# A change to a kernel

A Trainium2 kernel in Tile for eight cores. Each change is traced through the code before it is run; then its result is given, and at the end why.

## The inputs

From the reference program:

~~~python
D_MODEL = 1024
BATCH = 1
SEQ = 512
DEPTH = 1
CHUNK = 64
N_MIXERS = 2
N_GDN_LAYERS = (DEPTH + N_MIXERS - 1) // N_MIXERS
N_SB_LAYERS = DEPTH // N_MIXERS
GDN_HEAD_DIM = 128
GDN_QK_HEADS = D_MODEL // GDN_HEAD_DIM
GDN_V_HEADS = 2 * GDN_QK_HEADS
GDN_KEY_DIM = GDN_QK_HEADS * GDN_HEAD_DIM
GDN_VAL_DIM = GDN_V_HEADS * GDN_HEAD_DIM
GDN_CONV_DIM = 2 * GDN_KEY_DIM + GDN_VAL_DIM
GDN_IN_DIM = GDN_CONV_DIM + GDN_VAL_DIM + 2 * GDN_V_HEADS
CONV_WIDTH = 4
SB_HEAD_DIM = 64
SB_HEADS = D_MODEL // SB_HEAD_DIM
Q_BLOCK = 128
FFN_HIDDEN = -(-(8 * D_MODEL) // (3 * 256)) * 256
EPS = 1e-6
kernel_name = "hybrid_gdn_stickbreaking_trunk"
_drawn_inputs = setup_float32
def setup_float32(seed: int = 0) -> dict:
    key = jax.random.key(0)
    ks = jax.random.split(key, 20)
    nrm = jax.random.normal
    f32 = jnp.float32
    x = nrm(ks[0], (BATCH, SEQ, D_MODEL), f32)
    gdn_w_in = nrm(ks[1], (N_GDN_LAYERS, D_MODEL, GDN_IN_DIM), f32) * D_MODEL ** -0.5
    gdn_conv_w = nrm(ks[2], (N_GDN_LAYERS, GDN_CONV_DIM, CONV_WIDTH), f32) * CONV_WIDTH ** -0.5
    gdn_a_log = jnp.log(jax.random.uniform(ks[3], (N_GDN_LAYERS, GDN_V_HEADS), f32, 1.0, 16.0))
    dt = jnp.exp(jax.random.uniform(ks[4], (N_GDN_LAYERS, GDN_V_HEADS), f32,
                                    math.log(1e-3), math.log(1e-1)))
    gdn_dt_bias = dt + jnp.log(-jnp.expm1(-dt))
    gdn_norm_w = 1.0 + 0.02 * nrm(ks[5], (N_GDN_LAYERS, GDN_HEAD_DIM), f32)
    gdn_w_out = nrm(ks[6], (N_GDN_LAYERS, GDN_VAL_DIM, D_MODEL), f32) * GDN_VAL_DIM ** -0.5
    sb_w_qkv = nrm(ks[7], (N_SB_LAYERS, D_MODEL, 3 * D_MODEL), f32) * D_MODEL ** -0.5
    sb_w_o = nrm(ks[8], (N_SB_LAYERS, D_MODEL, D_MODEL), f32) * D_MODEL ** -0.5
    mix_norm_w = 1.0 + 0.02 * nrm(ks[9], (DEPTH, D_MODEL), f32)
    ffn_norm_w = 1.0 + 0.02 * nrm(ks[10], (DEPTH, D_MODEL), f32)
    ffn_w_gate = nrm(ks[11], (DEPTH, D_MODEL, FFN_HIDDEN), f32) * D_MODEL ** -0.5
    ffn_w_up = nrm(ks[12], (DEPTH, D_MODEL, FFN_HIDDEN), f32) * D_MODEL ** -0.5
    ffn_w_down = nrm(ks[13], (DEPTH, FFN_HIDDEN, D_MODEL), f32) * FFN_HIDDEN ** -0.5
    final_norm_w = 1.0 + 0.02 * nrm(ks[14], (D_MODEL,), f32)
    return {"x": x, "gdn_w_in": gdn_w_in, "gdn_conv_w": gdn_conv_w, "gdn_a_log": gdn_a_log,
            "gdn_dt_bias": gdn_dt_bias, "gdn_norm_w": gdn_norm_w, "gdn_w_out": gdn_w_out,
            "sb_w_qkv": sb_w_qkv, "sb_w_o": sb_w_o, "mix_norm_w": mix_norm_w,
            "ffn_norm_w": ffn_norm_w, "ffn_w_gate": ffn_w_gate, "ffn_w_up": ffn_w_up,
            "ffn_w_down": ffn_w_down, "final_norm_w": final_norm_w}
def setup_float32(seed=0):
    import zlib
    import numpy as np
    out = dict(_drawn_inputs(seed))
    spreads = {}
    factors = {'gdn_norm_w': 4.45, 'mix_norm_w': 2.993, 'ffn_norm_w': 4.415, 'final_norm_w': 2.871}
    for name, (base, spread) in spreads.items():
        noise = np.random.default_rng([zlib.crc32(name.encode()), seed]).standard_normal(out[name].shape)
        drawn = base * np.exp(spread * noise) if base else spread * noise
        out[name] = __import__('jax').numpy.asarray(drawn.astype(out[name].dtype))
    for name, factor in factors.items():
        out[name] = (out[name] * factor).astype(out[name].dtype)
    return out
def setup_inputs():
    return {k: jnp.asarray(v).astype(jnp.bfloat16) for k, v in setup_float32(0).items()}
~~~

## The kernel

This version passes the check below. Parts that the changes do not touch are left out, as marked.

~~~python
from concourse import mybir, masks
import concourse.bass as bass
from concourse.kernels.custom_comms import mesh
AF = mybir.ActivationFunctionType
ALU = mybir.AluOpType
BF = mybir.dt.bfloat16
F32 = mybir.dt.float32
G8 = [list(range(8))]
EPS = 1e-6
ALL = ("core_a", "core_b", "hbm")
def input_shard_spec():
    return {
# ... lines 13 to 16 left out
def bc(ap, axis, n):
    a = ap.unsqueeze(axis)
    shp = list(a.shape)
    shp[axis] = n
    return a.broadcast_to(shp)
def kernel(tc, ins, outs):
    nc = tc.nc
# ... lines 24 to 30 stand in the diff
                return sb.tile(shape, dt, name=name, tag=tag)
            return sb.tile(shape, dt, name=name)
        def bank(name, dt=F32, shape=None, tag="t"):
            return pp.tile(shape or [128, 512], dt, name=name, tag=tag, bufs={"t": 4, "f": 3, "s": 1}[tag])
# ... lines 35 to 44 stand in the diff
        wz = tl([128, 8, 256], BF, "wz", "wz")
        wba = tl([128, 8, 4], BF, "wba")
        cw = tl([128, 4, 4], BF, "cw")
# ... lines 48 to 56 stand in the diff
        nc.sync.dma_start(wba[:, :, 2:4], w_in[:, :, bass.ds(pid * 2 + 6160, 2)])
        nc.sync.dma_start(dt_b[:], ins["gdn_dt_bias"][0:1, bass.ds(pid * 2, 2)].partition_broadcast(128))
        nc.sync.dma_start(al_b[:], ins["gdn_a_log"][0:1, bass.ds(pid * 2, 2)].partition_broadcast(128))
        nc.sync.dma_start(wq[:], w_in[:, :, bass.ds(pid * 128, 128)])
        nc.sync.dma_start(cw[:, 0, :], cv[bass.ds(pid * 128, 128), :])
# ... lines 62 to 67 stand in the diff
        for i in range(4):
            nc.sync.dma_start(wo[:, 4 * i : 4 * i + 4, :], ins["gdn_w_out"][0, 512 * i : 512 * i + 512, :].rearrange("(k p) n -> p k n", p=128))
        wg = tl([128, 8, 352], BF, "wg")
        wu = tl([128, 8, 352], BF, "wu")
        wd = tl([128, 3, 1024], BF, "wd")
        nc.sync.dma_start(wg[:], ins["ffn_w_gate"][0].rearrange("(k p) n -> p k n", p=128))
        nc.sync.dma_start(wu[:], ins["ffn_w_up"][0].rearrange("(k p) n -> p k n", p=128))
        nc.sync.dma_start(wd[:, 0:2, :], ins["ffn_w_down"][0, 0:256, :].rearrange("(k p) n -> p k n", p=128))
        nc.sync.dma_start(wd[0:96, 2, :], ins["ffn_w_down"][0, 256:352, :])
        HS = [slice(0, 64), slice(64, 128)]
        E = mybir.EngineType
        v42 = lambda t: t.rearrange("p (n h) -> p n h", h=2)
        idb = tl([128, 128], BF, "idb")
        id32 = tl([128, 128], F32, "id32")
        mhalf = tl([128, 8], F32, "mhalf")
        U32 = tl([128, 128], F32, "U32")
        Ub = tl([128, 128], BF, "Ub")
        BD32 = tl([128, 128], F32, "BD32")
        Lb = tl([128, 128], BF, "Lb")
        half32 = tl([128, 2, 128], F32, "half32")
# ... lines 88 to 92 left out
        warm = tl([128, 512], BF, "warm")
        nw = tl([128, 28], F32, "nw")
        hT = tl([128, 8, 512], BF, "hT", "big0")
        ssx = tl([128, 4], F32, "ssx")
        rx = tl([128, 4], F32, "rx")
        dg = tl([128, 4, 4, 128], BF, "dg")
        pj = tl([128, 4, 515], BF, "pj")
        rb = tl([128, 512], F32, "rb")
        psm = bank("psm", tag="s")
        pba = psm[:, 0:16].rearrange("p (n c) -> p n c", c=4)
        pst = psm[:, 32:64]
        def mkdg(eng, g):
            eng.tensor_tensor(dg[:, g], bc(idb[:], 1, 4), bc(cw[:, g, :], 2, 128), ALU.mult)
# ... lines 106 to 121 left out
        with tc.manual_schedule(engines={E.PE, E.Activation, E.DVE, E.Pool}):
# ... lines 123 to 140 left out
            pnw = bank("pnw", BF, [128, 28], "f")
# ... lines 142 to 170 left out
            P.memset(half32[:], 0.0)
            P.memset(half32[0:64, 0, :], 1.0)
            P.memset(half32[64:128, 1, :], 1.0)
# ... lines 174 to 178 left out
                P.affine_select(out=mi[hs], in_=mi[hs], compare_op=ALU.is_ge, fill=-30000.0, base=0, pattern=[[1, 64]], channel_multiplier=-1)
            xtr(2)
# ... lines 181 to 187 stand in the diff
            V.tensor_copy(rxh[:, 0:3], rx[:, 0:3])
            V.tensor_tensor(rxl[:, 0:3], rx[:, 0:3], rxh[:, 0:3], ALU.subtract)
# ... lines 190 to 193 left out
            for hs in HS:
                P.tensor_copy(L64[hs], Lb[hs, hs])
                P.tensor_copy(U64[hs], Ub[hs, hs])
            for k in range(4, 8):
                xev(S, 1, k)
# ... lines 199 to 205 stand in the diff
                cs = slice(hf * 256, hf * 256 + 256)
                for k in range(8):
                    T.matmul(pk_[:, cs], wk[:, k, :], hT[:, k, cs], start=(k == 0), stop=(k == 7))
            def baproj(hf):
                for n in (2 * hf, 2 * hf + 1):
                    for k in range(8):
                        T.matmul(pba[:, n, :], hT[:, k, n * 128 : (n + 1) * 128], wba[:, k, :], start=(k == 0), stop=(k == 7))
            def rbmm(ns):
                for n in ns:
                    T.matmul(prb[:, n * 128 : (n + 1) * 128], rxh[:, n : n + 1].broadcast_to([128, 128]), idb[:], start=True, stop=False)
# ... lines 216 to 223 stand in the diff
            V.tensor_tensor(u[:, 0], pba[:, :, 2:4], bc(rx[:], 2, 2), ALU.mult)
            V.scalar_tensor_tensor(u[:, 1], pba[:, :, 0:2], -1.0, bc(rx[:], 2, 2), ALU.mult, ALU.mult)
            V.tensor_tensor(u[:, 0], u[:, 0], bc(dt_b[:], 1, 4), ALU.add)
# ... lines 227 to 229 left out
            for hf in range(2):
                cs = slice(hf * 256, hf * 256 + 256)
                S.activation(rb[:, cs], prb[:, cs], AF.Copy)
                V.tensor_tensor(pj[:, 1, 3 + hf * 256 : 259 + hf * 256], pk_[:, cs], rb[:, cs], ALU.mult)
# ... lines 234 to 245 left out
            gU = tl([128, 8, 64], BF, "gU")
            st = tl([128, 7, 8], F32, "st")
# ... lines 248 to 257 left out
            bq = bank("pq")
            for k in range(4):
                T.matmul(bq[:], wq[:, k, :], hT[:, k, :], start=(k == 0), stop=False)
            for hf in range(2):
                cs = slice(hf * 256, hf * 256 + 256)
                for j in range(4):
                    T.matmul(pck[:, cs], dg[:, 1, j, :], pj[:, 1, hf * 256 + j : hf * 256 + j + 256], start=(j == 0), stop=(j == 3))
            pEs = bank("pEs", F32, [128, 8, 64])
            T.matmul(pEs[:], idb[:], bc(ms[:], 1, 8), start=True, stop=False)
            pEi = bank("pEi", F32, [128, 8, 64])
            T.matmul(pEi[:], idb[:], bc(mi[:], 1, 8), start=True, stop=False)
# ... lines 269 to 281 stand in the diff
            nb = tl([128, 8], F32, "nb")
            nbb = tl([128, 8], BF, "nbb")
            pKK = bank("pKK", F32, [128, 4, 64], "f")
            psk = psm[:, 96:100]
            rk2 = tl([128, 4], F32, "rk2")
            rk = tl([128, 4], F32, "rk")
            Ns = [tl([128, 4, 64], BF, f"N{i}") for i in range(2)]
            S.activation(nb[:], st[:, 5], AF.Exp)
            S.activation(kth[:, c0], pck[:, c0], AF.Tanh, scale=0.5)
            S.activation(kth[:, c1], pck[:, c1], AF.Tanh, scale=0.5)
            S.activation(Es[:], pEs[:], AF.Exp)
            V.tensor_scalar(nbb[:], nb[:], -1.0, None, ALU.mult)
            V.scalar_tensor_tensor(kT[:, c0], kth[:, c0], 1.0, pck[:, c0], ALU.add, ALU.mult)
            V.scalar_tensor_tensor(kT[:, c1], kth[:, c1], 1.0, pck[:, c1], ALU.add, ALU.mult)
            V.tensor_tensor(sqk[:, c0], kT[:, c0], kT[:, c0], ALU.mult)
            S.activation(sqk[:, c1], kT[:, c1], AF.Square)
            bv = [bank("pv0", tag="f"), None]
# ... lines 299 to 305 stand in the diff
                    T.matmul(pKK[HS[c], n, :], ks, ks, start=True, stop=True)
            for n in range(4):
                T.matmul(psk[:, n : n + 1], sqk[:, n * 128 : (n + 1) * 128], ones[:, 0:1], start=True, stop=True)
# ... lines 309 to 315 stand in the diff
            def mkN(i):
                for n in (2 * i, 2 * i + 1):
                    V.scalar_tensor_tensor(Ns[i][:, 2 * (n % 2) : 2 * (n % 2) + 2, :], bc(pKK[:, n, :], 1, 2), rk2[:, n : n + 1], Es2[:, n], ALU.mult, ALU.mult)
            mkN(0)
# ... lines 320 to 354 stand in the diff
                        T.matmul(out[HS[c], m, :], lhsT[HS[c], m, :], rhs[HS[c], m, :], start=start, stop=(start or m == 3))
            def pb(name, dt=F32):
                return bank(name, dt, [128, 4, 64])
            D = [dict(N=Ns[i]) for i in range(2)]
            kd = tl([128, 8, 128], BF, "kd")
            kbn = tl([128, 8, 128], BF, "kbn")
            def tstep(name, f, eng, add=None):
                def run():
                    ps_ = []
                    for i in range(2):
                        p = pb("p" + name)
                        f(p, D[i])
                        ps_.append(p)
                    for i in range(2):
                        t = tl([128, 4, 64], BF, f"{name}_{i}")
                        if add == "I":
# ... lines 371 to 386 stand in the diff
                    for nm in ("N16", "T1", "N16T", "NT", "B32T", "B64T"):
# ... lines 388 to 405 stand in the diff
            BT = tl([128, 8, 64], BF, "BT")
            def mmw(p, lhsT, rhs, i, start=True):
# ... lines 408 to 410 left out
            def w1(i):
                p = bank("pW1", F32, [128, 4, 128])
                mmw(p, D[i]["T5"], kd, i)
                S.activation(W1[:, 4 * i : 4 * i + 2, :], p[:, 0:2], AF.Copy)
                V.tensor_copy(W1[:, 4 * i + 2 : 4 * i + 4, :], p[:, 2:4])
            def w2(i):
                p = pb("pW2")
                mmw(p, D[i]["T5"], ATf, i)
                S.activation(W2[:, 4 * i : 4 * i + 4, :], p[:], AF.Copy)
            def gt(i):
                p = bank("pGT", F32, [128, 4, 128])
                T.matmul(p[:], idb[:], W1[:, 4 * i : 4 * i + 4, :], start=True, stop=False)
                mmw(p, D[i]["X2"], W1, i, start=False)
                S.activation(GT[:, 4 * i : 4 * i + 2, :], p[:, 0:2], AF.Copy)
                V.tensor_copy(GT[:, 4 * i + 2 : 4 * i + 4, :], p[:, 2:4])
            def bt(i):
                p = pb("pBT")
                mmw(p, D[i]["X2"], W2, i)
# ... lines 429 to 447 stand in the diff
            ATf = AT[:].rearrange("p n h j -> p (n h) j")
            sqq = tl([128, 512], BF, "sqq")
            s2 = tl([128, 4], F32, "s2")
            sq = tl([128, 4], F32, "sq")
            vsc = tl([128, 8], BF, "vsc")
            vh = tl([128, 4, 2, 128], BF, "vh")
            vb = tl([128, 8, 128], BF, "vb")
            sz = tl([128, 4, 256], BF, "sz")
            B = {}
            def u_qconv():
                B["pcq"] = p = bank("pcq", tag="f")
                for j in range(4):
                    T.matmul(p[:], dg[:, 0, j, :], pj[:, 0, j : j + 512], start=(j == 0), stop=(j == 3))
            def e_qconv():
                S.activation(qT[:], B["pcq"][:], AF.Silu)
            def u_qk():
                B["pQK"] = p = bank("pQK", F32, [128, 4, 64], "f")
                for n in range(4):
                    for c in range(2):
                        cs = slice(n * 128 + c * 64, n * 128 + c * 64 + 64)
                        T.matmul(p[HS[c], n, :], kT[:, cs], qT[:, cs], start=True, stop=True)
# ... lines 469 to 478 stand in the diff
            def e_psq():
                V.tensor_scalar(s2[:], psm[:, 128:132], EPS, 16384.0, ALU.add, ALU.mult)
# ... lines 481 to 538 stand in the diff
                c_()
                pend()
# ... lines 541 to 545 left out
            def op_M(i, c, eng):
                p = bank("pMT", F32, [128, 4, 128])
                for m in range(4):
                    T.matmul(p[:, m, :], kbn[HS[c], 4 * i + m, :], GT[HS[c], 4 * i + m, :], start=True, stop=True)
                o_ = MT[:, c, 4 * i : 4 * i + 4, :]
                if eng is V:
                    V.tensor_copy(o_, p[:])
                else:
                    S.activation(o_, p[:], AF.Copy)
            def op_Q(i, c):
                p = bank("pQT", F32, [128, 4, 64], "f")
                for m in range(4):
                    mm_ = 4 * i + m
                    T.matmul(p[:, m, :], qr[HS[c], mm_ // 2, :], dE[HS[c], mm_, :], start=True, stop=False)
                    T.matmul(p[:, m, :], kbn[HS[c], mm_, :], BT[HS[c], mm_, :], start=False, stop=True)
                S.activation(QT[:, c, 4 * i : 4 * i + 4, :], p[:], AF.Copy)
# ... lines 562 to 566 left out
            orr = tl([128, 8], F32, "orr")
# ... lines 568 to 575 left out
            def chain(ch):
                n, c = ch // 2, ch % 2
                hist.append(list(Ss))
                if ch == 7:
                    return
                p = GV[ch]
                if ch > 0:
                    for h in range(2):
                        T.matmul(p[:, h, :], MT[:, c, 2 * n + h, :], Ss[h][:], start=False, stop=(h == 1))
                for h in range(2):
                    m = 2 * n + h
                    Sn = sb.tile([128, 128], BF, name=f"S{h}_{ch}")
                    if ch > 0:
                        V.scalar_tensor_tensor(Sn[:], Ss[h][:], ex[:, 2 + c, m : m + 1], p[:, h, :], ALU.mult, ALU.add)
                    else:
                        V.tensor_copy(Sn[:], p[:, h, :])
                    Ss[h] = Sn
# ... lines 593 to 599 stand in the diff
                for c in range(2):
                    if n == 0 and c == 0:
                        continue
                    for h in range(2):
                        T.matmul(po[HS[c], h, :], QT[:, c, 2 * n + h, :], hist[2 * n + c][h][:], start=False, stop=(h == 1))
            def outa(n):
                po = B["po", n]
                for h in range(2):
                    m = 2 * n + h
                    jk = sb.tile([128, 128], BF, name="jk", bufs=2)
                    S.activation(jk[:], po[:, h, :], AF.Square, accum_out=oss[:, m : m + 1])
# ... lines 611 to 617 stand in the diff
                    m = 2 * n + h
                    V.scalar_tensor_tensor(og[:, m, :], po[:, h, :], orr[:, m : m + 1], sz[:, n, h * 128 : h * 128 + 128], ALU.mult, ALU.mult)
            def outc(n):
                p = bank("poT", BF, [128, 2, 128])
# ... lines 622 to 678 stand in the diff
        P.memset(epsb[:], EPS)
        with tc.manual_schedule(engines={E.PE, E.Activation, E.DVE}):
            pxo = bank("pxo", BF, [128, 8, 64], "f")
            for k in range(8):
                T.transpose(pxo[:, k, :], xo[:, k * 128 : (k + 1) * 128], idb[0:64, 0:64])
            xoT = tl([128, 8, 64], BF, "xoT")
            S.activation(xoT[:], pxo[:], AF.Copy)
# ... lines 686 to 714 left out
        with tc.collective(replica_groups=G8, shared_outs=[t[:] for t in h2A] + [rA[:]], sems=5) as cc:
            incs = []
            for j in range(4):
                incs.append(cc.remote_dma_broadcast_einops(h2A[j][:], h2[j][:], remote_sem=cc.sems[j], repeat="R p c t -> S p R c t"))
            incs.append(cc.remote_dma_broadcast_einops(rA[:], rr[:], remote_sem=cc.sems[4], repeat="R p t -> S p R t"))
# ... lines 720 to 723 left out
        yb = [tl([128, 2, 512], BF, f"yb_{j}", f"xt{j}") for j in range(4)]
        yA = [tl([128, 8, 2, 64], BF, f"yA_{j}", ("wk", "wq", None, None)[j]) for j in range(4)]
        rbf = tl([128, 512], BF, "rbf")
        rAf = rA[:].rearrange("p r t -> p (r t)")
        with tc.manual_schedule(engines={E.PE, E.Activation, E.DVE}):
            grp = []
            for i in range(3):
                for w in (wg, wu):
                    grp.append((i, w, bank("pgu", tag="t" if i < 2 else "f")))
            def gmm(i, w, p, ks):
                n = 128 if i < 2 else 96
                for k in ks:
                    T.matmul(p[0:n, :].rearrange("p (r t) -> p r t", t=64), w[:, k, i * 128 : i * 128 + n], h2A[k // 2][:, :, k % 2, :], start=(k == 0), stop=(k == 7))
# ... lines 737 to 763 stand in the diff
                incs.append(cc.remote_dma_broadcast_einops(yA[j][:], yb[j][:], remote_sem=cc.sems[j], rearrange="R p c (S t) -> S p R c t"))
            for j in range(4):
                cc.wait_inc(cc.sems[j], incs[j], acquire=[yA[j][:]])
        yo = [tl([128, 256], BF, f"yo_{j}") for j in range(2)]
        yO = [tl([128, 8, 256], BF, f"yO_{j}", ("wv", "wz")[j]) for j in range(2)]
        y2 = tl([128, 8, 64], BF, "y2")
        rc = tl([128, 1], F32, "rc")
# ... lines 771 to 777 stand in the diff
                    T.matmul(p2[:], idb[:], yA[j][:, r], start=(r == 0), stop=(r == 7))
# ... lines 779 to 789 stand in the diff
            S.activation(yo[1][:], pf_[1][:].rearrange("p a b -> p (a b)"), AF.Copy, scale=rc[:, 0:1])
        with tc.collective(replica_groups=G8, shared_outs=[t[:] for t in yO], sems=2) as cc:
            incs = []
            for j in range(2):
                incs.append(cc.remote_dma_broadcast_einops(yO[j][:], yo[j][:], remote_sem=cc.sems[j], repeat="R p f -> S p R f"))
# ... lines 795 to 797 left out
        for j in range(2):
            fs = slice(256 * j, 256 * j + 256)
            nc.sync.dma_start(ov[0][:, :, fs], yO[j][0:64])
            nc.scalar.dma_start(ov[1][:, :, fs], yO[j][64:128])
~~~

## The check

Each version is built for the chip and then run in the instruction-level simulator with its race detector on. The run must end, and the outputs must be finite and agree with the reference within bounds. A version can fail by a data race, a semaphore race, a deadlock, NaN or inf, wrong values, a read of memory that it has not written, or a refusal by the build. The simulator fills memory that was never written with NaN and refuses most reads of bytes that still belong to an earlier tile. Tile gives a tile its slot at its first write; tiles of one tag take their slots in the order in which the code first writes them, while other ready work may be reordered; a deadlock over slots is found when the kernel is built. The race detector takes semaphore waits and drains, with what follows from them, as order. Queue order serves between TensorE's matmuls and transposes, except in the row-tile case below; on another engine it does not order a compute instruction's write after an earlier compute instruction's read, whatever the distance. It also counts as data races, when nothing orders them, two engines on one PSUM bank and 32-partition quadrant, reads included; two matmuls from different row tiles of one tiling mode into one bank and quadrant; and two Pool instructions in which different Q7 cores both read or both write the same 16 partitions, the cores being counted from each operand's start partition. A wait on an engine's compute instruction covers its earlier compute instructions. Most reads of SBUF or PSUM bytes last written under another tensor's name are refused, padding included.

## Change 1, to the kernel above

~~~diff
--- before.py
+++ after.py
@@ -24,7 +24,6 @@
     V, S, P, T = nc.vector, nc.scalar, nc.gpsimd, nc.tensor
     x = ins["x"][0]
     w_in = ins["gdn_w_in"][0].rearrange("(k p) n -> p k n", p=128)
-    pid = nc.sync.partition_id()
     with tc.sbuf_pool(name="sb", bufs=1) as sb, tc.psum_pool(name="ps", bufs=8) as pp:
         def tl(shape, dt, name, tag=None):
             if tag:
@@ -35,10 +34,11 @@
         xt = [tl([128, 1024], BF, f"xt{n}", f"xt{n}") for n in range(4)]
         nrm = tl([17, 128], BF, "nrm")
         mxn = tl([8, 128], BF, "mxn")
-        for n in range(4):
-            nc.sync.dma_start(xt[n][:], x[n * 128 : (n + 1) * 128, :])
-            if n == 0:
-                nc.sync.dma_start(mxn[:], ins["mix_norm_w"][0].rearrange("(k p) -> k p", p=128))
+        nc.sync.dma_start(xt[0][:], x[0:128, :])
+        nc.sync.dma_start(mxn[:], ins["mix_norm_w"][0].rearrange("(k p) -> k p", p=128))
+        for n in range(1, 4):
+            nc.scalar.dma_start(xt[n][:], x[n * 128 : (n + 1) * 128, :])
+        pid = nc.sync.partition_id()
         wk = tl([128, 8, 128], BF, "wk", "wk")
         wq = tl([128, 8, 128], BF, "wq", "wq")
         wv = tl([128, 8, 256], BF, "wv", "wv")
@@ -48,9 +48,6 @@
         dt_b = tl([128, 2], BF, "dt_b")
         al_b = tl([128, 2], BF, "al_b")
         cv = ins["gdn_conv_w"][0]
-        nc.sync.dma_start(nrm[0:8, :], ins["ffn_norm_w"][0].rearrange("(k p) -> k p", p=128))
-        nc.sync.dma_start(nrm[8:16, :], ins["final_norm_w"].rearrange("(k p) -> k p", p=128))
-        nc.sync.dma_start(nrm[16:17, :], ins["gdn_norm_w"][0:1, :])
         nc.sync.dma_start(wk[:], w_in[:, :, bass.ds(pid * 128 + 1024, 128)])
         nc.sync.dma_start(cw[:, 1, :], cv[bass.ds(pid * 128 + 1024, 128), :])
         nc.sync.dma_start(wba[:, :, 0:2], w_in[:, :, bass.ds(pid * 2 + 6144, 2)])
@@ -62,6 +59,9 @@
         nc.sync.dma_start(wv[:], w_in[:, :, bass.ds(pid * 256 + 2048, 256)])
         nc.sync.dma_start(cw[:, 2:4, :], cv[bass.ds(pid * 256 + 2048, 256), :].rearrange("(v p) j -> p v j", p=128))
         nc.sync.dma_start(wz[:], w_in[:, :, bass.ds(pid * 256 + 4096, 256)])
+        nc.sync.dma_start(nrm[0:8, :], ins["ffn_norm_w"][0].rearrange("(k p) -> k p", p=128))
+        nc.sync.dma_start(nrm[8:16, :], ins["final_norm_w"].rearrange("(k p) -> k p", p=128))
+        nc.sync.dma_start(nrm[16:17, :], ins["gdn_norm_w"][0:1, :])
         xo = tl([64, 1024], BF, "xo")
         nc.sync.dma_start(xo[:], x[bass.ds(pid * 64, 64), :])
         wo = tl([128, 16, 1024], BF, "wo")
@@ -181,7 +181,6 @@
             xtr(3)
             xsq(2)
             xr(2)
-            T.transpose(pnw[:, 0:17], nrm[:], idb[0:17, 0:17])
             dummy(2)
             for k in range(4):
                 xev(V, 1, k)
@@ -199,7 +198,6 @@
             V.tensor_copy(rxh[:, 3:4], rx[:, 3:4])
             V.tensor_tensor(rxl[:, 3:4], rx[:, 3:4], rxh[:, 3:4], ALU.subtract)
             mkdg(V, 1)
-            V.tensor_copy(nw[:, 0:17], pnw[:, 0:17])
             pk_ = bank("pprojk", tag="f")
             prb = bank("prb", tag="f")
             def kproj(hf):
@@ -216,8 +214,8 @@
                     T.matmul(prb[:, n * 128 : (n + 1) * 128], rxl[:, n : n + 1].broadcast_to([128, 128]), idb[:], start=False, stop=True)
             kproj(0)
             rbmm((0, 1, 2))
+            baproj(0)
             kproj(1)
-            baproj(0)
             baproj(1)
             rbmm((3,))
             u = tl([128, 2, 4, 2], F32, "u")
@@ -269,13 +267,8 @@
             for k in range(4, 6):
                 T.matmul(bq[:], wq[:, k, :], hT[:, k, :], start=False, stop=False)
             T.matmul(pEs[:], Ub[:], gL[:], start=False, stop=True)
-            T.matmul(pst[:, 0:8], U32[:], g[:], start=True, stop=True)
-            T.matmul(pst[:, 8:16], BD32[:], g[:], start=True, stop=True)
-            T.matmul(pst[:, 16:24], half32[:, 0, :], g[:], start=True, stop=True)
-            T.matmul(pst[:, 24:32], half32[:, 1, :], g[:], start=True, stop=True)
             for k in range(6, 8):
                 T.matmul(bq[:], wq[:, k, :], hT[:, k, :], start=False, stop=(k == 7))
-            T.matmul(pEi[:], Lb[:], gU[:], start=False, stop=True)
             ex = tl([128, 7, 8], F32, "ex")
             Es = tl([128, 8, 64], BF, "Es")
             Es2 = tl([128, 4, 2, 64], BF, "Es2")
@@ -299,7 +292,6 @@
             def vproj(h, ks):
                 for k in ks:
                     T.matmul(bv[h][:], wv[:, k, 128 * h : 128 * h + 128], hT[:, k, :], start=(k == 0), stop=(k == 7))
-            vproj(0, range(0, 3))
             for n in range(4):
                 for c in range(2):
                     ks = kT[:, n * 128 + c * 64 : n * 128 + c * 64 + 64]
@@ -309,7 +301,12 @@
             pkr = bank("pkr", BF, [128, 4, 128])
             for n in range(4):
                 T.transpose(pkr[:, n, :], kT[:, n * 128 : (n + 1) * 128], idb[:])
-            vproj(0, range(3, 8))
+            T.matmul(pst[:, 0:8], U32[:], g[:], start=True, stop=True)
+            T.matmul(pst[:, 8:16], BD32[:], g[:], start=True, stop=True)
+            T.matmul(pst[:, 16:24], half32[:, 0, :], g[:], start=True, stop=True)
+            T.matmul(pst[:, 24:32], half32[:, 1, :], g[:], start=True, stop=True)
+            T.matmul(pEi[:], Lb[:], gU[:], start=False, stop=True)
+            vproj(0, range(0, 4))
             V.tensor_tensor(Es2[:, 0:2].rearrange("p n h j -> p (n h) j"), Es[:, 0:4], bc(nbb[:, 0:4], 2, 64), ALU.mult)
             V.tensor_scalar(rk2[:], psk[:], 4 * EPS, None, ALU.add)
             V.reciprocal(rk2[:], rk2[:])
@@ -320,35 +317,32 @@
             V.tensor_tensor(Es2[:, 2:4].rearrange("p n h j -> p (n h) j"), Es[:, 4:8], bc(nbb[:, 4:8], 2, 64), ALU.mult)
             mkN(1)
             Ei = tl([128, 4, 2, 64], BF, "Ei")
-            S.activation(Ei[:].rearrange("p n h j -> p (n h) j"), pEi[:], AF.Exp)
-            V.tensor_copy(st[:, 0:4, :].rearrange("p a b -> p (a b)"), pst[:, 0:32])
-            V.tensor_tensor(st[:, 6], st[:, 0], st[:, 5], ALU.add)
-            V.tensor_tensor(st[:, 4], st[:, 1], st[:, 0], ALU.subtract)
-            S.activation(ex[:].rearrange("p a b -> p (a b)"), st[:].rearrange("p a b -> p (a b)"), AF.Exp)
-            S.preload_act_table_set("silu_and_others")
-            V.tensor_tensor(pj[:, 0, 3:515], bq[:], rb[:], ALU.mult)
             kr = tl([128, 4, 128], BF, "kr")
-            S.activation(kr[:], pkr[:], AF.Copy)
-            mplus = tl([128, 4], F32, "mplus")
-            P.memset(mplus[:], 0.5)
             id64 = tl([128, 64], BF, "id64")
             m16 = tl([128, 64], BF, "m16")
             m32 = tl([128, 64], BF, "m32")
             m64 = tl([128, 64], BF, "m64")
+            exb = tl([128, 7, 8], BF, "exb")
+            nbg = tl([128, 8], BF, "nbg")
+            qraw = tl([128, 512], F32, "qraw")
+            S.activation(qraw[:], bq[:], AF.Copy)
+            S.activation(Ei[:].rearrange("p n h j -> p (n h) j"), pEi[:], AF.Exp)
+            mplus = tl([128, 4], F32, "mplus")
+            P.memset(mplus[:], 0.5)
             for hs in HS:
                 P.tensor_copy(m16[hs], b16[hs, hs])
                 P.tensor_copy(id64[hs], idb[hs, hs])
                 P.tensor_tensor(m32[hs], b32[hs, hs], b16[hs, hs], ALU.subtract)
                 P.tensor_tensor(m64[hs], ones[hs, hs], b32[hs, hs], ALU.subtract)
-            exb = tl([128, 7, 8], BF, "exb")
-            nbg = tl([128, 8], BF, "nbg")
-            V.tensor_copy(exb[:].rearrange("p a b -> p (a b)"), ex[:].rearrange("p a b -> p (a b)"))
-            V.scalar_tensor_tensor(v42(nbg[:]), v42(ex[:, 6]), -1.0, bc(rk2[:], 2, 2), ALU.mult, ALU.mult)
             mkdg(P, 0)
-            mkdg(P, 2)
-            mkdg(P, 3)
-            dE = tl([128, 8, 64], BF, "dE")
-            P.tensor_tensor(dE[:], bc(id64[:], 1, 8), bc(exb[:, 0], 2, 64), ALU.mult)
+            def e_small():
+                V.tensor_copy(st[:, 0:4, :].rearrange("p a b -> p (a b)"), pst[:, 0:32])
+                V.tensor_tensor(st[:, 6], st[:, 0], st[:, 5], ALU.add)
+                V.tensor_tensor(st[:, 4], st[:, 1], st[:, 0], ALU.subtract)
+                S.activation(ex[:].rearrange("p a b -> p (a b)"), st[:].rearrange("p a b -> p (a b)"), AF.Exp)
+                S.preload_act_table_set("silu_and_others")
+                V.tensor_copy(exb[:].rearrange("p a b -> p (a b)"), ex[:].rearrange("p a b -> p (a b)"))
+                V.scalar_tensor_tensor(v42(nbg[:]), v42(ex[:, 6]), -1.0, bc(rk2[:], 2, 2), ALU.mult, ALU.mult)
             def mm(out, lhsT, rhs, start=True, stop=True):
                 for m in range(4):
                     for c in range(2):
@@ -371,16 +365,18 @@
                             V.tensor_tensor(t[:], ps_[i][:], bc(id64[:], 1, 4), ALU.add)
                         elif add:
                             V.tensor_tensor(t[:], ps_[i][:], D[i][add][:], ALU.add)
-                        elif eng == "S":
+                        elif eng[i] == "S":
                             S.activation(t[:], ps_[i][:], AF.Copy)
                         else:
                             V.tensor_copy(t[:], ps_[i][:])
                         D[i][name] = t
                 return run
             def first():
+                ps_ = []
                 for i in range(2):
                     d = D[i]
                     pNT = pb("pNT", BF)
+                    ps_.append(pNT)
                     for m in range(4):
                         for c in range(2):
                             T.transpose(pNT[HS[c], m, :], Ns[i][HS[c], m, :], idb[HS[c], HS[c]])
@@ -388,18 +384,25 @@
                         d[nm] = tl([128, 4, 64], BF, f"{nm}_{i}")
                     V.tensor_tensor(d["N16"][:], Ns[i][:], bc(m16[:], 1, 4), ALU.mult)
                     V.tensor_tensor(d["N16T"][:], pNT[:], bc(m16[:], 1, 4), ALU.mult)
-                    S.activation(d["NT"][:], pNT[:], AF.Copy)
+                for i in range(2):
+                    S.activation(D[i]["NT"][:], ps_[i][:], AF.Copy)
                 for i in range(2):
                     d = D[i]
                     V.tensor_tensor(d["T1"][:], d["N16"][:], bc(id64[:], 1, 4), ALU.add)
+                P.tensor_tensor(pj[:, 0, 3:515], qraw[:], rb[:], ALU.mult)
                 for i in range(2):
                     P.tensor_tensor(D[i]["B32T"][:], D[i]["NT"][:], bc(m32[:], 1, 4), ALU.mult)
+            def pool2():
+                mkdg(P, 2)
+                P.tensor_tensor(pj[:, 2, 3:515], vraw[0][:], rb[:], ALU.mult)
+                mkdg(P, 3)
+            def pool3():
                 for i in range(2):
                     P.tensor_tensor(D[i]["B64T"][:], D[i]["NT"][:], bc(m64[:], 1, 4), ALU.mult)
-                krb = bc(kr[:], 2, 2)
-                P.tensor_tensor(kd[:].rearrange("p (n h) d -> p n h d", h=2), krb, bc(v42(exb[:, 4]), 3, 128), ALU.mult)
-                P.tensor_tensor(kbn[:].rearrange("p (n h) d -> p n h d", h=2), krb, bc(v42(nbg[:]), 3, 128), ALU.mult)
                 P.tensor_tensor(rk[:], rk2[:], mplus[:], ALU.pow)
+                P.tensor_tensor(pj[:, 3, 3:515], vraw[1][:], rb[:], ALU.mult)
+            def e_kd(m):
+                S.activation(kd[:, m, :], kr[:, m // 2, :], AF.Copy, scale=ex[:, 4, m : m + 1])
             W1 = tl([128, 8, 128], BF, "W1")
             W2 = tl([128, 8, 64], BF, "W2")
             GT = tl([128, 8, 128], BF, "GT")
@@ -429,19 +432,20 @@
                 V.tensor_tensor(BT[:, 4 * i : 4 * i + 4, :], p[:], W2[:, 4 * i : 4 * i + 4, :], ALU.add)
             crit = [
                 first,
-                tstep("P2", lambda p, d: mm(p, d["N16T"], d["N16"]), "V"),
-                tstep("P2T", lambda p, d: mm(p, d["N16"], d["N16T"]), "S"),
-                tstep("P4", lambda p, d: mm(p, d["P2T"], d["P2"]), "V"),
-                tstep("P4T", lambda p, d: mm(p, d["P2"], d["P2T"]), "S"),
+                tstep("P2", lambda p, d: mm(p, d["N16T"], d["N16"]), "VS"),
+                tstep("P2T", lambda p, d: mm(p, d["N16"], d["N16T"]), "SV"),
+                tstep("P4", lambda p, d: mm(p, d["P2T"], d["P2"]), "VS"),
+                tstep("P4T", lambda p, d: mm(p, d["P2"], d["P2T"]), "SV"),
                 tstep("T2", lambda p, d: mm(p, d["P2T"], d["T1"]), "V", "T1"),
                 tstep("P8T", lambda p, d: mm(p, d["P4"], d["P4T"]), "V", "I"),
                 tstep("T3", lambda p, d: mm(p, d["P4T"], d["T2"]), "V", "T2"),
-                tstep("T4", lambda p, d: mm(p, d["P8T"], d["T3"]), "V"),
-                tstep("T4T", lambda p, d: mm(p, d["T3"], d["P8T"]), "S"),
-                tstep("X", lambda p, d: mm(p, d["B32T"], d["T4"]), "V"),
+                tstep("T4", lambda p, d: mm(p, d["P8T"], d["T3"]), "VS"),
+                tstep("T4T", lambda p, d: mm(p, d["T3"], d["P8T"]), "SV"),
+                tstep("X", lambda p, d: mm(p, d["B32T"], d["T4"]), "VS"),
                 tstep("T5", lambda p, d: mm(p, d["T4T"], d["X"]), "V", "T4"),
-                tstep("X2", lambda p, d: mm(p, d["B64T"], d["T5"]), "V"),
+                tstep("X2", lambda p, d: mm(p, d["B64T"], d["T5"]), "VS"),
             ]
+            dE = tl([128, 8, 64], BF, "dE")
             qT = tl([128, 512], BF, "qT")
             qr = tl([128, 4, 128], BF, "qr")
             AT = tl([128, 4, 2, 64], BF, "AT")
@@ -469,10 +473,12 @@
                 B["pqr"] = p = bank("pqr", BF, [128, 4, 128], "f")
                 for n in range(4):
                     T.transpose(p[:, n, :], qT[:, n * 128 : (n + 1) * 128], idb[:])
+            qk_s = tl([128, 4, 64], BF, "qk_s")
             def e_qk():
-                V.tensor_tensor(sqq[:], qT[:], qT[:], ALU.mult)
+                S.activation(qk_s[:], B["pQK"][:], AF.Copy)
                 S.activation(qr[:], B["pqr"][:], AF.Copy)
-                V.tensor_tensor(AT[:], bc(B["pQK"][:], 2, 2), Ei[:], ALU.mult)
+                P.tensor_tensor(sqq[:], qT[:], qT[:], ALU.mult)
+                P.tensor_tensor(AT[:], bc(qk_s[:], 2, 2), Ei[:], ALU.mult)
             def u_psq():
                 for n in range(4):
                     T.matmul(psm[:, 128 + n : 129 + n], sqq[:, n * 128 : (n + 1) * 128], ones[:, 0:1], start=True, stop=True)
@@ -481,58 +487,66 @@
                 V.reciprocal(s2[:], s2[:])
                 V.tensor_scalar(sq[:], s2[:], 128.0, None, ALU.mult)
                 P.tensor_tensor(sq[:], sq[:], mplus[:], ALU.pow)
-            def e_v0():
-                V.tensor_tensor(pj[:, 2, 3:515], bv[0][:], rb[:], ALU.mult)
+            vraw = [tl([128, 512], F32, f"vraw{h}") for h in range(2)]
+            def e_v(h):
+                S.activation(vraw[h][:], bv[h][:], AF.Copy)
             def u_v1(ks):
                 def f():
                     if bv[1] is None:
                         bv[1] = bank("pv1", tag="f")
                     vproj(1, ks)
                 return f
-            def e_v1():
-                V.tensor_tensor(pj[:, 3, 3:515], bv[1][:], rb[:], ALU.mult)
             def u_vconv(half):
                 def f():
-                    B["pvc"] = p = bank("pvc", F32, [128, 2, 2, 128], "f")
-                    for n2 in range(2):
-                        n = half * 2 + n2
-                        for h in range(2):
+                    B["pvc", half] = p = bank("pvc", F32, [128, 2, 2, 128], "f")
+                    for h in range(2):
+                        for n2 in range(2):
+                            n = half * 2 + n2
                             for j in range(4):
                                 T.matmul(p[:, n2, h, :], pj[:, 2 + h, n * 128 + j : n * 128 + j + 128], dg[:, 2 + h, j, :], start=(j == 0), stop=(j == 3))
                 return f
             def e_vconv(half):
+                if half == 0:
+                    V.tensor_tensor(v42(vsc[:]), v42(ex[:, 5]), bc(rk[:], 2, 2), ALU.mult)
+                S.activation(vh[:, half * 2 : half * 2 + 2], B["pvc", half][:], AF.Silu)
+                ms_ = slice(4 * half, 4 * half + 4)
+                P.tensor_tensor(vb[:, ms_], vh[:, half * 2 : half * 2 + 2].rearrange("p n h d -> p (n h) d"), bc(vsc[:, ms_], 2, 128), ALU.mult)
+            def u_z(n, part):
                 def f():
-                    if half == 0:
-                        V.tensor_tensor(v42(vsc[:]), v42(ex[:, 5]), bc(rk[:], 2, 2), ALU.mult)
-                    S.activation(vh[:, half * 2 : half * 2 + 2], B["pvc"][:], AF.Silu)
-                    ms_ = slice(4 * half, 4 * half + 4)
-                    P.tensor_tensor(vb[:, ms_], vh[:, half * 2 : half * 2 + 2].rearrange("p n h d -> p (n h) d"), bc(vsc[:, ms_], 2, 128), ALU.mult)
-                return f
-            def u_z(n):
-                def f():
-                    B["pz", n] = p = bank("pz", F32, [128, 256])
-                    for k in range(8):
-                        T.matmul(p[:], hT[:, k, n * 128 : (n + 1) * 128], wz[:, k, :], start=(k == 0), stop=(k == 7))
+                    if part == 0:
+                        B["pz", n] = bank("pz", F32, [128, 256], "f")
+                    for k in range(4 * part, 4 * part + 4):
+                        T.matmul(B["pz", n][:], hT[:, k, n * 128 : (n + 1) * 128], wz[:, k, :], start=(k == 0), stop=(k == 7))
                 return f
             def e_z(n):
+                S.activation(sz[:, n, :], B["pz", n][:], AF.Silu, scale=rx[:, n : n + 1])
+                P.tensor_tensor(sz[:, n, :], sz[:, n, :], sq[:, n : n + 1].broadcast_to([128, 256]), ALU.mult)
+            nop = lambda: None
+            def e0():
+                S.activation(kr[:], pkr[:], AF.Copy)
+                pool2()
+            def u_nw():
+                T.transpose(pnw[:, 0:17], nrm[:], idb[0:17, 0:17])
+            def seq(*fs):
                 def f():
-                    S.activation(sz[:, n, :], B["pz", n][:], AF.Silu, scale=rx[:, n : n + 1])
+                    for g_ in fs:
+                        g_()
                 return f
-            nop = lambda: None
+            kds = lambda *ms_: (lambda: [e_kd(m) for m in ms_])
             fill = [
+                (lambda: vproj(0, range(4, 8)), e_small),
+                (nop, seq(lambda: e_v(0), e0)),
+                (u_v1(range(0, 4)), nop),
+                (nop, kds(0, 1)),
                 (u_qconv, e_qconv),
-                (u_v1(range(0, 3)), e_v0),
+                (nop, kds(2, 3)),
+                (u_v1(range(4, 8)), seq(lambda: e_v(1), pool3)),
+                (u_qk, e_qk),
+                (nop, kds(4, 5)),
+                (u_vconv(0), nop),
+                (nop, kds(6, 7)),
                 (nop, nop),
-                (u_v1(range(3, 6)), nop),
-                (nop, nop),
-                (u_qk, e_qk),
-                (u_v1(range(6, 8)), nop),
-                (u_psq, e_psq),
-                (nop, e_v1),
-                (nop, nop),
-                (u_vconv(0), e_vconv(0)),
-                (nop, nop),
-                (u_vconv(1), e_vconv(1)),
+                (u_vconv(1), nop),
             ]
             pend = nop
             for c_, (uu, ee) in zip(crit, fill):
@@ -593,7 +607,7 @@
                 if ch >= 1:
                     op_GV(ch + 2)
             def outmm(n):
-                B["po", n] = po = bank("po", F32, [128, 2, 128], "f")
+                B["po", n] = po = bank("po", F32, [128, 2, 128], "f" if n < 2 else "t")
                 for h in range(2):
                     for c in range(2):
                         T.matmul(po[HS[c], h, :], BT[HS[c], 2 * n + h, :], vb[HS[c], 2 * n + h, :], start=(h == 0), stop=(n == 0 and c == 0 and h == 1))
@@ -611,7 +625,6 @@
                 ms2 = slice(2 * n, 2 * n + 2)
                 V.tensor_scalar(orr[:, ms2], oss[:, ms2], s2[:, n : n + 1], EPS, ALU.mult, ALU.add)
                 P.tensor_tensor(orr[:, ms2], orr[:, ms2], mhalf[:, 0:2], ALU.pow)
-                P.tensor_tensor(orr[:, ms2], orr[:, ms2], sq[:, n : n + 1].broadcast_to([128, 2]), ALU.mult)
             def outb(n):
                 po = B["po", n]
                 for h in range(2):
@@ -622,57 +635,76 @@
                 for h in range(2):
                     T.transpose(p[:, h, :], og[:, 2 * n + h, :], idb[:])
                 S.activation(oT[:, :, n * 128 : (n + 1) * 128], p[:], AF.Copy, scale=nw[:, 16:17])
+            z = lambda n, part: u_z(n, part)()
+            def dummy2(n):
+                p = bank("pwarm2", tag="f")
+                for _ in range(n):
+                    T.matmul(p[:], warm[:, 0:128], warm[:], start=True, stop=True)
+            P.tensor_tensor(kbn[:].rearrange("p (n h) d -> p n h d", h=2), bc(kr[:], 2, 2), bc(v42(nbg[:]), 3, 128), ALU.mult)
+            P.tensor_tensor(dE[:], bc(id64[:], 1, 8), bc(exb[:, 0], 2, 64), ALU.mult)
             w1(0)
+            e_vconv(0)
+            w1(1)
+            u_psq()
+            gt(0)
             w2(0)
-            gt(0)
-            w1(1)
+            z(0, 0)
+            e_vconv(1)
             op_GV(0)
             op_GV(1)
             op_M(0, 1, V)
             op_M(0, 0, S)
-            bt(0)
+            e_psq()
+            z(0, 1)
+            gt(1)
+            u_nw()
+            V.tensor_copy(nw[:, 0:17], pnw[:, 0:17])
             chain(0)
             op_GV(2)
-            gt(1)
+            bt(0)
             w2(1)
+            e_z(0)
             chain(1)
             op_Q(0, 1)
+            z(1, 0)
+            chain(2)
             op_M(1, 0, S)
-            chain(2)
+            z(1, 1)
+            chain(3)
+            op_M(1, 1, S)
+            op_Q(0, 0)
+            e_z(1)
+            chain(4)
+            bt(1)
             outmm(0)
-            op_M(1, 1, S)
-            chain(3)
-            op_Q(0, 0)
-            bt(1)
-            chain(4)
+            z(2, 0)
             outa(0)
+            chain(5)
+            op_Q(1, 0)
+            z(2, 1)
             outmm(1)
-            u_z(0)()
-            chain(5)
-            e_z(0)()
-            op_Q(1, 0)
+            chain(6)
+            e_z(2)
             op_Q(1, 1)
-            u_z(1)()
             outa(1)
-            chain(6)
+            outb(0)
             chain(7)
-            outb(0)
-            e_z(1)()
+            z(3, 0)
             outmm(2)
+            outb(1)
             outmm(3)
-            u_z(2)()
             outa(2)
-            outb(1)
             outa(3)
+            z(3, 1)
             outc(0)
-            u_z(3)()
-            e_z(2)()
+            e_z(3)
             outc(1)
             outb(2)
-            e_z(3)()
+            outb(3)
             outc(2)
-            outb(3)
             outc(3)
+            dummy2(4)
+            S.preload_act_table_set("sqrt_and_others")
         oA = tl([128, 8, 2, 64], BF, "oA")
         mesh.tile_mesh_alltoall_device(tc, oA[:], oT[:], "R p h (S t) -> S p R h t", replica_groups=G8)
         epsb = tl([128, 1], F32, "epsb")
@@ -737,27 +769,44 @@
             for i, w, p in grp:
                 gmm(i, w, p, (0, 1))
             V.tensor_copy(rbf[:], rAf)
-            for i in range(3):
+            sg_, sr_ = {}, {}
+            def gate(i):
                 n = 128 if i < 2 else 96
-                pg, pu = grp[2 * i][2], grp[2 * i + 1][2]
                 gmm(*grp[2 * i], range(2, 8))
+                tg = sb.tile([128, 512], F32, name="tg", bufs=1)
+                sg_[i] = sb.tile([128, 512], BF, name="sg", bufs=1)
+                sr_[i] = sb.tile([128, 512], BF, name="sr", bufs=2)
+                V.tensor_tensor(tg[0:n, :], grp[2 * i][2][0:n, :], rAf[0:n, :], ALU.mult)
+                S.activation(sg_[i][0:n, :], tg[0:n, :], AF.Silu)
+                V.tensor_tensor(sr_[i][0:n, :], sg_[i][0:n, :], rbf[0:n, :], ALU.mult)
+            def up(i):
+                n = 128 if i < 2 else 96
                 gmm(*grp[2 * i + 1], range(2, 8))
-                tg = sb.tile([128, 512], F32, name="tg", bufs=2)
-                sg = sb.tile([128, 512], BF, name="sg", bufs=2)
-                sr = sb.tile([128, 512], BF, name="sr", bufs=2)
-                V.tensor_tensor(tg[0:n, :], pg[0:n, :], rAf[0:n, :], ALU.mult)
-                S.activation(sg[0:n, :], tg[0:n, :], AF.Silu)
-                V.tensor_tensor(sr[0:n, :], sg[0:n, :], rbf[0:n, :], ALU.mult)
-                V.tensor_tensor(act[0:n, i, :], pu[0:n, :], sr[0:n, :], ALU.mult)
+                V.tensor_tensor(act[0:n, i, :], grp[2 * i + 1][2][0:n, :], sr_[i][0:n, :], ALU.mult)
+            gate(0)
+            up(0)
+            gate(1)
+            gate(2)
+            up(1)
+            up(2)
+            py = {}
+            def down(c, is_):
+                if c not in py:
+                    py[c] = bank("py")
+                for i in is_:
+                    n = 128 if i < 2 else 96
+                    T.matmul(py[c][:], wd[0:n, i, c * 128 : (c + 1) * 128], act[0:n, i, :], start=(i == 0), stop=(i == 2))
+            def dev(c):
+                if c % 2 == 0:
+                    V.tensor_copy(yb[c // 2][:, c % 2, :], py[c][:])
+                else:
+                    S.activation(yb[c // 2][:, c % 2, :], py[c][:], AF.Copy)
+            for c in range(3):
+                down(c, (0, 1))
             for c in range(8):
-                p = bank("py")
-                for i in range(3):
-                    n = 128 if i < 2 else 96
-                    T.matmul(p[:], wd[0:n, i, c * 128 : (c + 1) * 128], act[0:n, i, :], start=(i == 0), stop=(i == 2))
-                if c % 2 == 0:
-                    V.tensor_copy(yb[c // 2][:, c % 2, :], p[:])
-                else:
-                    S.activation(yb[c // 2][:, c % 2, :], p[:], AF.Copy)
+                down(c, (2,) if c < 3 else (0, 1, 2))
+                dev(c)
+            S.preload_act_table_set("sqrt_and_others")
         with tc.collective(replica_groups=G8, shared_outs=[t[:] for t in yA], sems=4) as cc:
             incs = []
             for j in range(4):
@@ -771,7 +820,7 @@
         with tc.manual_schedule(engines={E.PE, E.Activation, E.DVE}):
             pnc = bank("pnc", F32, [128, 1], "s")
             pf_ = [bank(f"pfin{f}", BF, [128, 2, 128], "t") for f in range(2)]
-            for j in range(4):
+            def ysum(j):
                 js = slice(2 * j, 2 * j + 2)
                 p2 = bank("p2", F32, [128, 2, 64], "f")
                 for r in range(8):
@@ -779,11 +828,20 @@
                 V.tensor_tensor(x2[:, js], p2[:], x1[:, js], ALU.add)
                 S.activation(sqy[:, js], x2[:, js], AF.Square)
                 V.tensor_tensor(y2[:, js], x2[:, js], bc(nw[:, 8 + 2 * j : 10 + 2 * j], 2, 64), ALU.mult)
+            def yfin(j):
                 for c in (2 * j, 2 * j + 1):
                     for a in range(2):
                         T.matmul(pnc[HS[a], :], sqy[:, c, :], ones[:, 0:1], start=(c == 0), stop=(c == 7))
                 for c in (2 * j, 2 * j + 1):
                     T.transpose(pf_[(c % 4) // 2][HS[c // 4], c % 2, :], y2[:, c, :], idb[:])
+            ysum(0)
+            ysum(1)
+            yfin(0)
+            ysum(2)
+            yfin(1)
+            yfin(2)
+            ysum(3)
+            yfin(3)
             S.activation(rc[:], pnc[:], AF.Sqrt, scale=1.0 / 1024, bias=epsb[:, 0:1])
             V.reciprocal(rc[:], rc[:])
             V.tensor_scalar(yo[0][:], pf_[0][:].rearrange("p a b -> p (a b)"), rc[:, 0:1], None, ALU.mult)
~~~

### Trace

1. The hunks, in order.
- `pid` moves below the first loads; `xt[1..3]` load on `nc.scalar`; `nrm` loads come after `wz`.
- The transpose of `nrm` into `pnw[:, 0:17]` (tag "f") and the copy to `nw[:, 0:17]` leave the early phase.
- `baproj(0)` goes before `kproj(1)` (banks `psm`, `pk_`).
- The `pst` matmuls and the last `pEi` matmul go behind `pkr`; `vproj(0)` is split 0..3 / 4..7.
- New `qraw`, `vraw`, `qk_s`; `pj` rows 0, 2, 3, `sqq` and `AT` go to Pool; `kd` to ScalarE in eight pieces; `kbn` and `dE` after the loop.
- `tstep` engines are per half; `first` is reordered; `fill` is rewritten.
- `pz` moves to tag "f", `po` 2 and 3 to "t"; `sq` is folded into `sz`; the chain is reordered; `dummy2` and table preloads are added.
- The FFN splits into `gate`/`up`/`down`/`dev`; `tg` and `sg` get one buffer; the final sum is pipelined as `ysum`/`yfin`.

2. Loads. `pid` is a sync register and every printed `bass.ds(pid...)` stands on `nc.sync` after its new place. `xt[0]` uses static indices. The first printed reader of `nrm` is now `u_nw`, and Tile makes it wait. Closed.

3. Early `pnw`. Are its other columns used before? `nw` has 28 columns and the moved part is 0:17; the `mxn` part is in left-out lines. Printed readers of `nw[:, 0:17]` are `nw[:, 16:17]` in `outc` and `nw[:, 8+2j...]` in the last block, both after the new copy. The count 17 is odd, so a 2-byte transpose zeroes the half-word of column 17; no printed line reads that column.

4. The serious question: if `pnw` was first written early for `mxn`, it holds one of three "f" slots until the late copy. Are two slots enough? The worst case is walked.
- `pk_` and `prb` fill the other two; both are released by the `rb` and `pj[:, 1]` lines, which wait on no later PE work.
- `pKK` and `pv0` come next. `pKK` ends at `mkN(1)`, `pv0` at `e_v(0)`. The tag of `pck` is left out; if it were "f", kT would already have released it before `pKK`.
- The loop shows `c_()` then `pend()`; the rest is left out, and `uu()` followed by `pend = ee` is taken. Trip 0: `first`, then `vproj(0, 4..7)`. Trip 2: `P2T`, `e_v(0)`, `e0`, then `pv1`. Trip 4: `pcq`, giving `pnw, pv1, pcq` = 3. Trip 5: `e_qconv` frees `pcq`. Trip 7: `e_v(1)` frees `pv1`, then `pQK` and `pqr`: 3. Trip 8: `e_qk` frees both. Trip 9: `pvc` 0. Trip 12: `pvc` 1: 3 with `pnw`.
- Then `e_vconv(0)` frees `pvc` 0, `z(0, 0)` takes it: `pnw, pvc1, pz0`. `e_vconv(1)` frees one. `u_nw` and the copy free `pnw`.
Never above three.

5. Would `op_GV(0)` and `op_GV(1)` need "f" before `u_nw`? Their bank tag is left out. In the passing order, `outmm(0)` holds a "f" bank until `outb(0)`, and after `chain(3)` two GV banks are live when `op_Q(0, 0)` asks for another; with GV in "f" that would be four of three with `chain(4)` queued behind. That order passes, so those later GV banks stand in "t". The "s" slot belongs to `psm`. Nothing printed gives ch 0 and 1 another tag.

6. "f" after that. `op_Q(0, 1)` is transient; `pz1` ends at `e_z(1)`. Then `po0, pz2, pQT` are three; `outmm(1)` waits only for the `QT` copy on ScalarE, whose predecessor `outa(0)` needs `po0`, already issued. `po0, pz2, po1`: `e_z(2)` precedes `op_Q(1, 1)`. `outb(0)` precedes `z(3, 0)`. `dummy2` comes after `outb(1)` and `e_z(3)`. No cycle.

7. "t", four slots. `pkr` lives from the transposes to `e0` in trip 2. `first` needs two `pNT`: `bq` and `pEi` are released by `qraw` and `Ei`, placed before the loop. `P2` and `P2T` take two each beside `pkr` and wait only on evacuations earlier in program order. In the chain, two GV banks plus transient `pMT`, `pGT`, `pBT`, `pW2` stay within four. At the end `po2`, `po3` and `poT` make three; GV 6 ends at `chain(6)`. Closed.

8. Producers before consumers in the chain. `outmm(0)` needs `QT[:, 1, 0:2]` (`op_Q(0, 1)`), BT half 0 (`bt(0)`) and `hist[1]`: all before. `outmm(1)` needs `op_Q(0, 0)`, `hist[2..3]`: present. `outmm(2)` and `(3)` need `op_Q(1, 0)`, `op_Q(1, 1)`, `hist[7]`: `chain(7)` precedes them. `chain(4)` needs `MT[:, 0, 4:6]` from `op_M(1, 0, S)`, `chain(5)` needs `op_M(1, 1, S)`: both issued. `bt(0)` follows `w2(0)`; `bt(1)` follows `w2(1)`. `op_M` reads `kbn`, written on Pool just before `w1(0)`.

9. Producers inside the loop. Both `crit` and `fill` count 13. `kd` pieces 0..7 come at trips 4, 6, 9, 11, all before `w1(0)`; `kr` and `ex` are ready by trip 2. `B64T` is written in `pool3` (trip 7), read at X2 (trip 12). `rk` is written in `pool3`, read in `e_vconv(0)`. `dg` 0 and `pj` 0 precede `u_qconv`; `dg` 2, 3 and `pj` 2, 3 precede `u_vconv(0)`. `vraw` is bound before the loop runs. `sqq` precedes `u_psq`, and `e_psq` precedes `e_z(0)`. `eng[i]` is indexed only where `add` is empty, and those strings have two letters.

10. Engine legality. The Trainium skill's PSUM page says GpSimd cannot touch PSUM. The operands of the new and moved Pool instructions include `qraw`, `vraw`, `qk_s`, `rb`, `Ei`, `qT`, `sz`, `sq`, `kr`: all SBUF. They start at partition 0 and span 128, so each Q7 core keeps its own 16 partitions. `e_kd` passes a `[128, 1]` F32 scale, as the `outc` scale does.

11. Accumulation bits. The PSUM page says a first matmul clears bits over the whole bank and its quadrants. Is any open group in a bank interrupted? `pEi`, `pv0`, `pv1` and `pz` are split, but each has its own bank. `psm` groups finish one after another: `baproj(0)`, `baproj(1)`, `psk`, `pst`, psq. `pvc` with h outermost still closes each j group. `pnc` gets c = 0..7 in order through `yfin(0..3)`. Closed.

12. Values. Earlier `orr` was multiplied by `sq`; now `sz` is, and `og = po * orr * sz` is the same product with one more bf16 rounding. `kd` uses F32 `ex` rather than `exb`. `qk_s` adds one bf16 rounding ahead of a bf16 `AT`. All small.

13. FFN. One `tg`: the write for i = 1 waits for the Silu of i = 0. One `sg`: Silu 2 waits for `sr_[1]`, earlier on VectorE than `tg` 2. `sr` has two: 1 and 2 coexist after `up(0)` frees 0. `py` 0..2 take "t" banks released by groups 0 and 1; c = 3 takes the fourth; `dev(0)` precedes c = 4. No cycle.

14. Space: growth is `qraw` 2 KiB, `vraw` 4 KiB, `qk_s` 0.5 KiB, less 3 KiB from `tg` and `sg`. Small.

15. Forecast. The riskiest point is the long life of `pnw` in "f"; `e_vconv(0)` before `z(0, 0)`, and `u_nw` before the later "f" users, keep it within three. Next is the unseen tag of `op_GV`, which the passing order points to "t". No certain fault was found, so a pass is expected.

Verdict before the run: it passes the check (chance of passing: 85 in 100).

### Result

The version passed the check.

## Why change 1 passed

A near version deadlocked:

~~~text
concourse.bass_interp.DeadlockException: Deadlock detected!
Tile po_1228 (needed by I-1229, InstMatmult from kernel.py::613) is waiting for a slot of tag 'f' of pool 'ps' (bufs=3); all of that tag's slots are held by po_1179, po_1219, pz_1214.
If the tiles on a line above must be live at the same time, raise bufs= for their tag or give some of them another tag.
Core 0, ins I-1230, InstMatmult from kernel.py::613 deadlocked waiting for instruction I-1229, InstMatmult from kernel.py::613 to start in instruction I-1230
Core 0, ins I-1231, InstMatmult from kernel.py::613 deadlocked waiting for instruction I-1230, InstMatmult from kernel.py::613 to start in instruction I-1231
[cut]
~~~

From that version to this one:

~~~diff
--- before.py
+++ after.py
@@ -608,5 +608,5 @@
                     op_GV(ch + 2)
             def outmm(n):
-                B["po", n] = po = bank("po", F32, [128, 2, 128], "f")
+                B["po", n] = po = bank("po", F32, [128, 2, 128], "f" if n < 2 else "t")
                 for h in range(2):
                     for c in range(2):
@@ -692,8 +692,8 @@
             z(3, 0)
             outmm(2)
+            outb(1)
             outmm(3)
             outa(2)
             outa(3)
-            outb(1)
             z(3, 1)
             outc(0)
~~~

The place most likely to break is tag "f", with three slots, where the chain ends. The rule comes from the message: a tile waits while all slots of its tag are held.

In the near version `outmm(3)` asked for a fourth "f" bank. The holders `po_1179`, `po_1219` and `pz_1214` fit the banks of `outmm(1)`, `outmm(2)` and `z(3, 0)`. The first is released by `outb(1)`, which stood after `outa(3)`. `outa(3)` squares `po` of 3 on ScalarE, and its `V.tensor_scalar(orr[:, ms2], ...)` needs that result. VectorE is under `tc.manual_schedule`, so `outb(1)` could not pass it. `z(3, 1)`, needed before `e_z(3)` frees the `pz` bank, stood behind the stuck matmuls on TensorE. The third bank is freed by `outb(2)`, later still. No holder could let go.

Two edits break this cycle. `"f" if n < 2 else "t"` takes the last two `po` banks out of "f", leaving only `po` of 1 and `pz` of 3 there. `outb(1)` now stands before `outa(2)` and `outa(3)` on VectorE, so reading out `po` of 1 no longer waits behind them. By the count, either edit alone looks sufficient; no run of either alone is shown.

In "t", `po` of 2 and 3 with up to two `poT` banks make four, the tag's limit.

On a chip. No chip run of this version is shown, and a pass in the simulator leaves that open.

The trace in hindsight. The forecast was right. Steps 6 and 7 decided it: together they count "f" and "t" through the end of the chain with `po` 2 and 3 in "t". Step 15 ranked the long life of `pnw` first, whereas the near run broke at `outmm(3)`; the order of `outb(1)` against `outa(3)` was never examined.

Step 7's "`po2`, `po3` and `poT` make three" is short: `outc(1)` precedes `outb(2)`, so two `poT` banks can be live, making four, still within the limit.

Steps 3, 4 and 5 rested on left-out lines: the `mxn` part of `pnw`, the loop's tail and the tag of `op_GV`. The pass settles that the slots suffice. Step 5's count keeps the later `op_GV` banks out of "f" if each call takes one bank; the tag itself is not printed.

To carry over. When work in a manually scheduled chain is reordered, check at each new bank of a full tag that the instruction releasing a held bank does not stand, on its own engine, behind one that needs the new bank's result.
